# A change to a kernel

A Trainium2 kernel in raw Bass. Each change is traced through the code before it is run; then its result is given, and at the end why.

## The inputs

From the reference program:

~~~python
D_MODEL = 1024
BATCH = 1
SEQ = 256
DEPTH = 2
RET_HEADS = 4
RET_DK = 128
RET_DV = 256
RET_QK = RET_HEADS * RET_DK
RET_V = RET_HEADS * RET_DV
RET_CHUNK = 128
ROPE_BASE = 10000.0
SB_HEADS = 8
SB_DH = 64
SB_W = SB_HEADS * SB_DH
SB_BLOCK = 128
FF = ((8 * D_MODEL + 3 * 256 - 1) // (3 * 256)) * 256
NORM_EPS = 1e-6
IN_SPLITS = (RET_QK, RET_QK, RET_V, RET_V, SB_W, SB_W, SB_W, D_MODEL, D_MODEL)
IN_COLS = sum(IN_SPLITS)
HEAD_DIM = 64
MLA_HEADS = 8
MLA_Q_RANK = 256
MLA_KV_RANK = 128
MLA_NOPE = 64
MLA_ROPE = 32
MLA_V = 64
DSA_HEADS = 4
IDX_HEADS = 8
IDX_DIM = 32
DSA_TOPK_MAX = 256
DIL_CONFIGS = ((128, 1), (512, 4), (2048, 16))
DIL_HEADS = 4
MIX_WIDTH = (MLA_HEADS + DSA_HEADS + DIL_HEADS) * HEAD_DIM
ROPE_THETA = 500000.0
ROT_HEAD_DIMS = HEAD_DIM // 4
ROT_IDX_DIMS = IDX_DIM // 4
Q_BLOCK = 128
N_GROUPS = 4
EXPERTS_PER_GROUP = 8
TOP_K_IN_GROUP = 2
EXPERT_HIDDEN = 256
DEEPNORM_ALPHA = (2.0 * DEPTH) ** 0.25
DEEPNORM_BETA = (8.0 * DEPTH) ** -0.25
def setup_inputs(seed=0):
    out = dict(first_inputs(seed))
    for name, value in second_inputs(seed + 1).items():
        if name != "x":
            out[name + "_2"] = value
    return out
def setup_inputs(seed=0):
    import zlib
    import numpy as np
    out = dict(_drawn_inputs(seed))
    spreads = {}
    factors = {'mla_q_norm_2': 8.0,
     'mla_kv_norm_2': 7.293,
     'router_group_b_2': 7.055,
     'router_expert_b_2': 6.209}
    for name, (base, spread) in spreads.items():
        noise = np.random.default_rng([zlib.crc32(name.encode()), seed]).standard_normal(out[name].shape)
        drawn = base * np.exp(spread * noise) if base else spread * noise
        out[name] = __import__('jax').numpy.asarray(drawn.astype(out[name].dtype))
    for name, factor in factors.items():
        out[name] = (out[name] * factor).astype(out[name].dtype)
    return out
~~~

## The kernel

This version passes the check below. Parts that the changes do not touch are left out, as marked.

~~~python
from contextlib import ExitStack
import concourse.bass as bass
import numpy as np
from concourse import mybir
F32 = mybir.dt.float32
F32R = mybir.dt.float32r
BF16 = mybir.dt.bfloat16
I32 = mybir.dt.int32
U32 = mybir.dt.uint32
ALU = mybir.AluOpType
ACT = mybir.ActivationFunctionType
AX_X = mybir.AxisListType.X
P = 128
LAYERS = 2
SEQ = 256
TT = SEQ // P
D = 1024
KT = D // P
BANKS = 8
RING = 6
HIGH = 3
EXPERT_SLOTS = 12
KINDS = ("gate", "up", "down")
UNIT = 2048
EPS = 1e-6
# ... lines 26 to 28 left out
FF = 2816
PAIRS = FF // (2 * P)
# ... lines 31 to 34 left out
TRI = SEQ + P
HM, NOPE, ROPE, VM = 8, 64, 32, 64
QR, KVR = 256, 128
HD = 64
HI, DI = 8, 32
HX = 4
# ... lines 41 to 61 left out
    def __init__(self, seq, after=None):
        self.start = {} if after is None else {r: after.end(r) for r in set(after.start) | set(after.per)}
        self.per, self.place = {}, {}
        for key, r in seq:
# ... lines 66 to 71 left out
    def before(self, key, layer, more=0):
# ... lines 73 to 78 left out
    def __init__(self, sem, per, start=0):
        self.sem, self.per, self.start = sem, per, start
    def at(self, layer, k):
        return layer * self.per + (self.start + k)
# ... lines 83 to 143 left out
    order = ["C", "A", "B", "q0", "q1", "uq", "ukv", "k0", "k1", "v0", "v1"]
# ... lines 145 to 155 left out
    half = DK // 2
# ... lines 157 to 163 left out
        for j0, i0, n, at in ((0, 0, SEQ, 0), (P, P, P, SEQ)):
# ... lines 165 to 168 left out
    for _, half in ROT.values():
# ... lines 170 to 187 left out
def build(nc, src, out, debug=None):
    banks = mixer_banks()
    units = mixer_units()
# ... lines 191 to 193 left out
    with ctx:
        def sb(name, shape, dt=F32):
            return ctx.enter_context(nc.sbuf_tensor(name, shape, dt))
        def sem(name):
            return ctx.enter_context(nc.semaphore(name))
        def signal(name, per, start=0):
            return Signal(sem(name), per, start)
# ... lines 201 to 209 left out
        def split(view, of_twins=None):
            for name, first, n, of in of_twins or twins:
                reach = sum((count - 1) * step for step, count in [list(d) for d in view.ap][1:])
                if name == view.tensor.name and first <= view.offset and view.offset + reach < first + n:
                    return bass.AP(of, view.offset - first, [[n, P]] + [list(d) for d in view.ap][1:])
            assert view.tensor.dtype == F32R
            return view
        ring, at = sb_split("ring", [P, RING, UNIT])
        twin(ring, at, 0, RING * UNIT)
        ident = sb("ident", [P, P])
        suffix = sb("suffix", [P, P])
        ones = sb("ones", [P, P])
        minus_half = sb("minus_half", [P, 4])
        lstat = sb("lstat", [P, 3, 4])
        H = sb("H", [P, TT, D])
        xn, at = sb_split("xn", [P, TT, D])
        twin(xn, at, 0, TT * D)
        T8, at = sb_split("T8", [P, KT, SEQ])
        twin(T8, at, 0, KT * SEQ)
        T8low = xn.rearrange("p t (k n) -> p (t k) n", n=SEQ)
        high, at = sb_split("high", [P, HIGH, UNIT])
        twin(high, at, 0, HIGH * UNIT)
        gains = sb("gains", [P, 2, KT])
        stat = sb("stat", [P, 8])
# ... lines 234 to 265 left out
        gfinal = carve(D)
# ... lines 267 to 280 left out
        rg = carve(TT, D)
        gr = carve(TT, D)
        gs = carve(TT, D)
# ... lines 284 to 294 left out
        guT = retT[:, 4:8, :]
        guTlow = retTlow[:, 0:4, :]
# ... lines 297 to 302 left out
        before = carve(P)
# ... lines 304 to 381 left out
        filled = [sem(f"filled{b}") for b in range(BANKS)]
        landed = [sem(f"landed{s}") for s in range(EXPERT_SLOTS)]
        unit_read = signal("unit_read", len(CHUNKS) + 3 + 1 + 3 + 2 * PAIRS - 1)
        high_done = signal("high_done", len(units.place))
        low_done = signal("low_done", len(units.place))
# ... lines 387 to 403 stand in the diff
        rotated = signal("rotated", 4)
# ... lines 405 to 429 left out
        ret_gated = signal("ret_gated", 2)
        rT_act = signal("rT_act", 4)
        rT_dve = signal("rT_dve", 4)
        ret_out = signal("ret_out", 4)
        sb_gated = signal("sb_gated", 4)
        merged = signal("merged", 4)
        mT_act = signal("mT_act", 4)
        mT_dve = signal("mT_dve", 4)
        g_silu = signal("g_silu", 2 * PAIRS)
        gu_mul = signal("gu_mul", 2 * PAIRS)
        gu_high = signal("gu_high", 2 * PAIRS)
        gu_done = signal("gu_done", 2 * PAIRS)
# ... lines 442 to 446 left out
        x_ready = signal("x_ready", 4, TT)
# ... lines 448 to 519 left out
        def bank_of(key):
            return ps[:, banks[key], :]
# ... lines 522 to 524 left out
        for kp in range(4):
# ... lines 526 to 549 left out
        for kp in range(4):
# ... lines 551 to 559 left out
        for by, signal_ in ((BY_ACT, u_act), ([c for c, _, _ in CHUNKS2 if c not in BY_ACT], u_dve)):
# ... lines 561 to 583 left out
        order = list(units.place)
# ... lines 585 to 590 left out
        units_per_step = order.index(("gate", 4)) - order.index(("gate", 2))
        def released(key, l, step=0):
            if key in said_at:
                return unit_read.sem, unit_read.at(l, said_at[key]) + step * said_per_step
            name, u = key
            fill = {"up": ("gu", 2 * u + 1), "down": ("ffn", 3), "w_ret_o": ("ret", 3), "w_sb_o": ("sb", 3),
                    "w_out": ("wo", 3)}.get(name, (name, 1))
            return filled[banks[fill]], banks.before(fill, l) + 1 + step
# ... lines 599 to 605 left out
        def released2(key, l):
            name = key[0]
            if name in KINDS:
                fill = ("gu", 0, key[2]) if name != "down" else ("yg", 0, key[2], 1)
                return filled[banks2[fill]], in_pass(fill, l, key[1]) + 1
            if key in said2_at:
                return unit_read2.sem, unit_read2.at(l, said2_at[key])
            fill = {"uq": ("uq", 3), "ukv": ("ukv", 3), "w_o_2": ("wo", 3)}.get(name, (name, 1))
# ... lines 614 to 624 stand in the diff
            nc.vector.wait_ge(high_done.sem, high_done.at(l, n + 1) + step * units_per_step)
            slot = ring[:, units[order[n]], :]
            nc.vector.tensor_tensor(split(slot), slot, split(high[:, n % HIGH, :]),
                                    ALU.subtract).then_inc(low_done.sem, 1)
        def high_part2(n, l):
            key = split2[n]
            nc.scalar.wait_ge(landed[units2[key]], (units2.before(key, l) + 1) * 16)
            if n >= HIGH:
                nc.scalar.wait_ge(*released2(split2[n - HIGH], l))
            nc.scalar.activation(split(high[:, n % HIGH, 0:used(key)]), ring[:, units2[key], 0:used(key)],
                                 ACT.Copy).then_inc(high2_done.sem, 1)
        def low_part2(n, l):
            nc.vector.wait_ge(high2_done.sem, high2_done.at(l, n + 1))
            slot = ring[:, units2[split2[n]], 0:used(split2[n])]
            nc.vector.tensor_tensor(split(slot), slot, split(high[:, n % HIGH, 0:used(split2[n])]),
                                    ALU.subtract).then_inc(low2_done.sem, 1)
        def product3(acc, stationary, moving, start, stop, of=split):
            (sh, sl), (mh, ml) = [tuple(of(a) for a in pair) for pair in (stationary, moving)]
            nc.tensor.matmul(acc, sh, mh, start=start, stop=False)
            nc.tensor.matmul(acc, sh, ml, start=False, stop=False)
            return nc.tensor.matmul(acc, sl, mh, start=False, stop=stop)
# ... lines 646 to 656 left out
        def _(sp_):
            col = dict(CHUNKS)
            def source(key, l):
# ... lines 660 to 663 left out
                if name in ("gate", "up"):
                    w = src["w_gate_up"].rearrange("l (p k) n -> (l p) k n", k=KT)
                    first = (name == "up") * FF
# ... lines 667 to 677 left out
            def wait_released(key, l):
                sp_.wait_ge(*released(key, l))
            def on_all(row):
                return row.rearrange("(a d) -> a d", a=1).to_broadcast([P, row.shape[0]])
            table_small = [(freq[:, 0, :], src["c_freq"]), (freq[:, 1, :], src["c_sign"]),
# ... lines 683 to 689 stand in the diff
                    sp_.wait_ge(nT_dve.sem, nT_dve.at(l, 0))
# ... lines 691 to 698 stand in the diff
                    if l == 0 and n == RING:
                        for to, of in table_small:
                            sp_.dma_start(to, of, allow_slow_non_contiguous=True).then_inc(first_in, 16)
                    slot = units[key]
                    if n >= RING:
                        wait_released(order[n - RING], l)
# ... lines 705 to 707 left out
                    sp_.dma_start(into(key), source(key, l)).then_inc(landed[slot], 16)
# ... lines 709 to 738 left out
            def into2(key, width=None):
                name = key[0]
                if name in KINDS:
                    slot = expert_slots(name, key[2], key[3])
                    slot = slot if name == "down" else slot[:, KINDS.index(name), :]
                else:
                    slot = ring[:, units2[key], :]
# ... lines 746 to 755 left out
            for l in range(LAYERS):
                for n, key in enumerate(dense):
                    slot = units2[key]
# ... lines 759 to 811 left out
            sp_.wait_ge(x_ready.sem, x_ready.at(LAYERS, 0))
            sp_.dma_start(out.rearrange("b (t p) d -> (b p) t d", p=P), H[:]).then_inc(out_done, 16)
            sp_.wait_ge(out_done, 16)
        @block.tensor
        def _(pe):
            def claim(key, l, more=0):
                old = held_before(banks, key)
                if old is not None:
# ... lines 820 to 828 stand in the diff
                return T8[:, k, cols], T8low[:, k, cols]
            def keep_running(acc, n):
                for _ in range(n):
                    nc.tensor.matmul(acc, ones[:].bitcast(BF16)[:, 0:P],
                                     ones[:].bitcast(BF16).unsqueeze(1).to_broadcast([P, 2, 2 * P]),
# ... lines 834 to 843 stand in the diff
                                          start=(u == 0 and k == 0), stop=(u == 1 and k == 3))
                        if u == 1:
                            mm.then_inc(filled[banks[(c, t)]], 1)
                    if u == 0:
                        mm.then_inc(unit_read.sem, 1)
            def project_turned(c, l):
                for u in range(2):
                    w = weights((c, u), l)
                    for b in range(2):
                        acc = claim((c, b), l) if u == 0 else bank_of((c, b))
                        for j in range(2):
                            cols = slice((2 * b + j) * P, (2 * b + j + 1) * P)
# ... lines 856 to 858 left out
                        if u == 1:
                            mm.then_inc(filled[banks[(c, b)]], 1)
                    if u == 0:
                        mm.then_inc(unit_read.sem, 1)
            def turn(key, a, b, l):
                acc = claim(key, l)
                for j, block_ in enumerate((a, b)):
                    for t in range(TT):
# ... lines 867 to 875 stand in the diff
                    turn((name, b), lambda t: qk[:, which, t, 2 * b * P:(2 * b + 1) * P],
                         lambda t: qk[:, which, t, (2 * b + 1) * P:(2 * b + 2) * P], l)
            def triangle(key, kt_, qt_, l):
                acc = claim(key, l)
                nc.tensor.matmul(acc[:, 0:SEQ], kt_[:, 0:P], qt_, start=True, stop=True)
                nc.tensor.matmul(acc[:, SEQ:TRI], kt_[:, P:SEQ], qt_[:, P:SEQ], start=True,
                                 stop=True).then_inc(filled[banks[key]], 1)
# ... lines 883 to 900 left out
            def retention_out(h, l):
# ... lines 902 to 906 left out
                nc.tensor.matmul(acc[:, DV:2 * DV], ST[:, h, SEQ:TRI], v[1], start=False,
                                 stop=True).then_inc(filled[banks[("ro", h)]], 1)
            def output_product(name, w_name, aT, n_units, l, ready, per_unit):
# ... lines 910 to 926 stand in the diff
                for name, at in (("gate", 0), ("up", SEQ)):
                    w = weights((name, p), l, step)
                    for j in range(2):
                        key = ("gu", 2 * p + j)
                        acc = claim(key, l, step * 4) if name == "gate" else bank_of(key)
                        for k in range(KT):
                            if first and name == "gate" and j == 0:
                                pe.wait_ge(nT_dve.sem, nT_dve.at(l, 8 + k + 1))
                            mm = product3(acc[:, at:at + SEQ], [a[:, k, j * P:(j + 1) * P] for a in w], X(k),
                                          start=(k == 0), stop=(k == KT - 1))
                        if name == "up":
                            mm.then_inc(filled[banks[key]], 1)
                    if name == "gate":
# ... lines 940 to 965 stand in the diff
                project_turned("sk", l)
# ... lines 967 to 995 left out
                for kp in range(4):
                    turn(("rT", kp), lambda t: retn[:, t, 2 * kp * P:(2 * kp + 1) * P],
# ... lines 998 to 1010 stand in the diff
                down(0, l, 0, begin=True)
                with pe.Fori(0, (PAIRS - 3) // 2) as it:
# ... lines 1013 to 1150 left out
            for l in range(LAYERS):
# ... lines 1152 to 1244 left out
                def moe_pass(pass_):
# ... lines 1246 to 1326 left out
                    first = pass_ == 0
# ... lines 1328 to 1375 left out
        def _(act):
            def content(key, l, more=0):
# ... lines 1378 to 1389 stand in the diff
                                             scale=gains[:, w, 2 * kp + j:2 * kp + j + 1]).then_inc(nT_act.sem, 1)
            def leave(key, l, to, signal_, scale=1.0):
                nc.scalar.activation(to, content(key, l), ACT.Copy, scale=scale).then_inc(signal_.sem, 1)
            def leave_high(key, l, to, signal_):
                nc.scalar.activation(split(to), content(key, l)[:, 0:to.shape[1]],
# ... lines 1395 to 1410 stand in the diff
                        leave((name, b), l, flat(to[:, 2 * b:2 * b + 2, :]), sqk_in, scale)
                    high_parts(*{"sq": (8, 9), "sk": (10, 11)}[name])
# ... lines 1413 to 1470 left out
                for t in range(TT):
                    nc.scalar.activation(gs[:, t, :], gs[:, t, :], ACT.Sigmoid).then_inc(gates.sem, 1)
                high_parts(29, 33)
                for kp in range(4):
# ... lines 1475 to 1482 stand in the diff
                        if i >= 4:
                            act.wait_ge(gu_mul.sem, gu_mul.at(l, i - 3) + step * 4)
                        nc.scalar.activation(silu_g[:, i % 4, :], acc[:, 0:SEQ], ACT.Silu).then_inc(g_silu.sem, 1)
                first = order.index(("gate", 2))
# ... lines 1487 to 1490 left out
                with act.Fori(0, (PAIRS - 3) // 2) as it:
                    for p in (2, 3):
                        for n in range(3):
                            high_part(first + 1 + 3 * (p - 2) + n, l, it)
# ... lines 1495 to 1500 stand in the diff
                return bank2(key)
            def leave2(key, l, to, signal_, rows=P, width=512, scale=1.0, at=0):
                acc = content2(key, l)[0:rows, at:at + width]
                nc.scalar.activation(to, acc, ACT.Copy, scale=scale).then_inc(signal_.sem, 1)
# ... lines 1505 to 1511 left out
            for l in range(LAYERS):
# ... lines 1513 to 1522 left out
                for n, (lo, hi) in enumerate(((0, 256), (256, 384))):
                    for t in range(TT):
                        nc.scalar.activation(relu[:, t, lo:hi], U[:, t, lo:hi], ACT.Square,
                                             accum_out=lstat[:, 0, 2 * n + t:2 * n + t + 1]).then_inc(latent_sq.sem, 1)
# ... lines 1527 to 1620 left out
                def more_passes(done):
                    with act.If(passes <= done):
                        skip_pass(PASSES - done)
                    with act.Else():
                        moe_pass(done)
                        if done + 1 < PASSES:
                            more_passes(done + 1)
                more_passes(1)
        @block.vector
        def _(dve):
# ... lines 1631 to 1647 stand in the diff
                        if j == 0:
                            dve.wait_ge(nT_act.sem, nT_act.at(l, 8 * w + k + 2))
                        nc.vector.scalar_tensor_tensor(out=split(T8low[:, k, :]),
                                                       in0=acc[:, j * SEQ:(j + 1) * SEQ],
                                                       scalar=gains[:, w, k:k + 1], in1=split(T8[:, k, :]), op0=ALU.mult,
                                                       op1=ALU.subtract).then_inc(nT_dve.sem, 1)
# ... lines 1654 to 1672 left out
                                        ALU.mult).then_inc(rotated.sem, 1)
            def flat(a):
# ... lines 1675 to 1683 stand in the diff
                c1 = 6.28125
                c2 = float(np.float32(np.round((two_pi - c1) * 2 ** 20) / 2 ** 20))
# ... lines 1686 to 1705 left out
            def signs():
                dve.wait_ge(table_done, 3)
                for t in range(TT):
                    nc.vector.tensor_tensor(rotation[1][:, t, :], rotation[1][:, t, :], freq[:, 1, :],
                                            ALU.mult).then_inc(table_step, 1)
                dve.wait_ge(table_step, N_ANGLES + TT)
            for l in range(LAYERS):
                def low_parts(first, last):
# ... lines 1714 to 1721 stand in the diff
                for which, name in enumerate(("rq", "rk")):
                    low_parts(*((3, 3), (4, 5))[which])
# ... lines 1724 to 1735 left out
                for h in range(HS + 1):
# ... lines 1737 to 1741 left out
                    if h >= 1:
                        g = h - 1
                        dve.wait_ge(ln_done.sem, ln_done.at(l, g + 1))
                        nc.vector.scalar_tensor_tensor(out=sp[:, g, :], in0=z[:, g, :], scalar=0.0,
                                                       in1=lnt[:, g % 2, :], op0=ALU.max,
                                                       op1=ALU.add).then_inc(sp_done.sem, 1)
                    if h == 3:
                        low_part(14, l)
                    if h == 6:
# ... lines 1751 to 1756 stand in the diff
                    if h < HR:
                        acc = content(("ro", h), l)
# ... lines 1759 to 1802 left out
                for i in range(4):
                    t, cols = i // 2, slice(i % 2 * 512, (i % 2 + 1) * 512)
                    nc.vector.tensor_tensor(xn[:, t, cols], content(("ret", i), l), gr[:, t, cols],
                                            ALU.mult).then_inc(ret_out.sem, 1)
                low_parts(32, 33)
                for i in range(4):
# ... lines 1809 to 1835 stand in the diff
                            dve.wait_ge(gu_done.sem, gu_done.at(l, i - 3) + step * 4)
                        dve.wait_ge(g_silu.sem, g_silu.at(l, i + 1) + step * 4)
                        nc.vector.tensor_tensor(gu_full[:, i % 4, :], bank_of(("gu", i))[:, SEQ:2 * SEQ],
                                                silu_g[:, i % 4, :], ALU.mult).then_inc(gu_mul.sem, 1)
                first = order.index(("gate", 2))
# ... lines 1841 to 1844 left out
                with dve.Fori(0, (PAIRS - 3) // 2) as it:
                    for p in (2, 3):
                        for n in range(3):
                            low_part(first + 1 + 3 * (p - 2) + n, l, it)
# ... lines 1849 to 1860 stand in the diff
            def leave2(key, l, to, signal_, rows=P, width=512):
# ... lines 1862 to 1875 left out
            for l in range(LAYERS):
# ... lines 1877 to 1926 left out
                for h in range(HI):
# ... lines 1928 to 1930 left out
                    for t, (lo, hi) in enumerate(((0, P), (P, TRI))):
# ... lines 1932 to 1934 left out
                        else:
                            last = nc.vector.scalar_tensor_tensor(out=score[:, lo:hi], in0=relu[:, h % 2, lo:hi],
# ... lines 1937 to 2074 left out
                for t in range(TT):
                    last = nc.vector.scalar_tensor_tensor(
# ... lines 2077 to 2087 left out
                def make_picks(four, pass_):
                    dve.wait_ge(rank_ready.sem, rank_ready.at(l, 1) + pass_)
                    for t in range(TT):
                        last = nc.vector.scalar_tensor_tensor(
# ... lines 2092 to 2114 left out
                def moe_pass(pass_):
# ... lines 2116 to 2145 left out
                    for d in range(DUOS):
# ... lines 2147 to 2158 left out
                        for half in range(2):
                            cols = slice(half * 512, (half + 1) * 512)
# ... lines 2161 to 2167 left out
                    for i in range(4):
                        t, cols = i // 2, slice(i % 2 * 512, (i % 2 + 1) * 512)
# ... lines 2170 to 2187 left out
                def more_passes(done):
# ... lines 2189 to 2191 left out
                    with dve.Else():
                        moe_pass(done)
                        if done + 1 < PASSES:
                            more_passes(done + 1)
                        else:
                            second_norm(PASSES)
                more_passes(1)
# ... lines 2199 to 2206 stand in the diff
                nc.gpsimd.affine_select(out=blocks, in_=blocks, pattern=[[0, 2], [1, P]], compare_op=ALU.is_gt,
                                        fill=0.0, base=0, channel_multiplier=-1).then_inc(signal_.sem, 1)
            pool.wait_ge(const_set, 1)
            inverse_rms(0, 0)
            for l in range(LAYERS):
# ... lines 2212 to 2219 left out
                for h in range(HR):
                    wait_apart(pool, head_var.sem, head_var.at(l, h + 1))
                    nc.gpsimd.tensor_scalar(rstd[:, h, :], mv[:, h, :, 1], EPS, None, ALU.add).then_inc(pool_step, 1)
                    pool.wait_ge(pool_step, h + 1)
                    nc.gpsimd.tensor_tensor(rstd[:, h, :], rstd[:, h, :], minus_half[:, 0:2],
                                            ALU.pow).then_inc(head_rstd.sem, 1)
                for h in range(HS):
                    causal(h, w_exp, w_masked, l)
                for i in (0, 2):
                    t, cols = i // 2, slice(i % 2 * 512, (i % 2 + 1) * 512)
                    pool.wait_ge(ret_out.sem, ret_out.at(l, i + 1))
                    pool.wait_ge(sb_gated.sem, sb_gated.at(l, i + 1))
                    nc.gpsimd.tensor_tensor(xn[:, t, cols], xn[:, t, cols], gs[:, t, cols],
                                            ALU.add).then_inc(merged.sem, 1)
                inverse_rms(l, 1)
                def split_product(i, step):
                    if i >= 4:
                        pool.wait_ge(unit_read.sem, unit_read.at(l, said_at["down", (i - 4) // 2])
                                     + step * said_per_step)
                    wait_apart(pool, gu_mul.sem, gu_mul.at(l, i + 1) + step * 4)
                    nc.gpsimd.tensor_copy(split(guT[:, i % 4, :]), gu_full[:, i % 4, :]).then_inc(gu_high.sem, 1)
                    pool.wait_ge(gu_high.sem, gu_high.at(l, i + 1) + step * 4)
                    nc.gpsimd.tensor_tensor(split(guTlow[:, i % 4, :]), gu_full[:, i % 4, :], split(guT[:, i % 4, :]),
                                            ALU.subtract).then_inc(gu_done.sem, 1)
# ... lines 2244 to 2308 left out
    src = {name: nc.dram_tensor(f"in_{name}", a.shape, mybir.dt.from_np(a.dtype), kind="ExternalInput").ap()
           for name, a in arrays.items()}
# ... lines 2311 to 2314 left out
~~~

## The check

Each version is built for the chip and then run in the instruction-level simulator with its race detector on. The run must end, and the outputs must be finite and agree with the reference within bounds. A version can fail by a data race, a semaphore race, a deadlock, NaN or inf, wrong values, a read of memory that it has not written, or a refusal by the build. The simulator fills memory that was never written with NaN and refuses most reads of bytes that still belong to an earlier tile.

## Change 1, to the kernel above

~~~diff
--- before.py
+++ after.py
@@ -387,17 +387,19 @@
         first_in = sem("first_in")
         ident_in = sem("ident_in")
         const_in = sem("const_in")
-        x_in = sem("x_in")
+        x_in = [sem(f"x_in{t}") for t in range(TT)]
+        first_high = sem("first_high")
+        first_low = sem("first_low")
         out_done = sem("out_done")
         const_set = sem("const_set")
         dve_step = sem("dve_step")
         act_step = sem("act_step")
         pool_step = sem("pool_step")
-        h_added = signal("h_added", 8, 3)
-        sumsq = signal("sumsq", 4)
+        h_added = signal("h_added", 8, 4)
+        sumsq = signal("sumsq", 8)
         gains_in = signal("gains_in", 32)
-        meansq = signal("meansq", 2)
-        rms = signal("rms", 2)
+        meansq = signal("meansq", 4)
+        rms = signal("rms", 4)
         xn_done = signal("xn_done", 4)
         nT_act = signal("nT_act", 16)
         nT_dve = signal("nT_dve", 16)
@@ -614,11 +616,25 @@
             return filled[banks2[fill]], banks2.before(fill, l) + 1
         def used(key):
             return 4 * COL2[key[0]][1] if key[0] in COL2 else UNIT
+        def first_high_part():
+            nc.scalar.wait_ge(landed[units[order[0]]], 16)
+            for n, done in enumerate((first_high, high_done.sem)):
+                cols = slice(n * UNIT // 2, (n + 1) * UNIT // 2)
+                nc.scalar.activation(split(high[:, 0, cols]), ring[:, units[order[0]], cols],
+                                     ACT.Copy).then_inc(done, 1)
+        def first_low_part():
+            for n, (ready, done) in enumerate(((first_high, first_low), (high_done.sem, low_done.sem))):
+                cols = slice(n * UNIT // 2, (n + 1) * UNIT // 2)
+                nc.vector.wait_ge(ready, 1)
+                slot = ring[:, units[order[0]], cols]
+                nc.vector.tensor_tensor(split(slot), slot, split(high[:, 0, cols]), ALU.subtract).then_inc(done, 1)
         def high_part(n, l, step=0):
             key = order[n]
             nc.scalar.wait_ge(landed[units[key]], (units.before(key, l) + 1 + step) * 16)
             if n >= HIGH:
                 nc.scalar.wait_ge(*released(order[n - HIGH], l, step))
+            elif l > 0:
+                nc.scalar.wait_ge(*released(order[n - HIGH], l - 1))
             nc.scalar.activation(split(high[:, n % HIGH, :]), ring[:, units[key], :],
                                  ACT.Copy).then_inc(high_done.sem, 1)
         def low_part(n, l, step=0):
@@ -683,7 +699,10 @@
                            (pos_i[:], src["positions_2"].rearrange("b (t p) -> p (b t)", p=P))]
             small = [(rope1, src["c_rope"]), (decay, src["c_decay"]), (suffix[:], src["c_suffix"]),
                      (gfinal, on_all(src["norm_final"]))]
-            sp_.dma_start(H[:], src["x"].rearrange("b (t p) d -> (b p) t d", p=P)).then_inc(x_in, 16)
+            for t in range(TT):
+                sp_.dma_start(H[:, t, :], src["x"].rearrange("b (t p) d -> (b p) t d", p=P)[:, t, :]).then_inc(x_in[t], 16)
+                if t == 0:
+                    sp_.dma_start(ident[:], src["c_ident"]).then_inc(ident_in, 16)
             for l in range(LAYERS):
                 if l > 0:
                     sp_.wait_ge(nT_act.sem, nT_act.at(l, 0))
@@ -691,8 +710,6 @@
                 for w, g in enumerate(("norm_mix", "norm_ffn")):
                     sp_.dma_start(gains[:, w, :], src[g][l].rearrange("(p k) -> p k", k=KT)).then_inc(gains_in.sem, 16)
                 for n, key in enumerate(order):
-                    if l == 0 and n == 1:
-                        sp_.dma_start(ident[:], src["c_ident"]).then_inc(ident_in, 16)
                     if l == 0 and n == 3:
                         for to, of in small:
                             sp_.dma_start(to, of, allow_slow_non_contiguous=True).then_inc(const_in, 16)
@@ -820,9 +837,12 @@
                     signal_, k = bank_read[old]
                     pe.wait_ge(signal_.sem, signal_.at(l, k) + more)
                 return bank_of(key)
-            def weights(key, l, step=0):
+            def weights(key, l, step=0, in_halves=False):
                 n = order.index(key)
-                pe.wait_ge(low_done.sem, low_done.at(l, n + 1) + step * units_per_step)
+                if in_halves:
+                    pe.wait_ge(first_low, 1)
+                else:
+                    pe.wait_ge(low_done.sem, low_done.at(l, n + 1) + step * units_per_step)
                 k = 8 if key[0] in ("gate", "up") else 4 if key[0] in dict(CHUNKS) else 2
                 return [a.rearrange("p (k n) -> p k n", k=k) for a in (high[:, n % HIGH, :], ring[:, units[key], :])]
             def X(k, cols=slice(None)):
@@ -834,10 +854,13 @@
                                      start=True, stop=True)
             def project(c, l, piece=None):
                 for u in range(2):
-                    w = weights((c, u), l)
+                    in_halves = piece is not None and l == 0 and u == 0
+                    w = weights((c, u), l, in_halves=in_halves)
                     for t in range(TT):
                         acc = claim((c, t), l) if u == 0 else bank_of((c, t))
                         for k in range(4):
+                            if in_halves and t == 0 and k == 2:
+                                pe.wait_ge(low_done.sem, 1)
                             if piece is not None and t == 0:
                                 pe.wait_ge(nT_dve.sem, nT_dve.at(l, piece + 4 * u + k + 1))
                             mm = product3(acc, X(4 * u + k, slice(t * P, (t + 1) * P)), [a[:, k, :] for a in w],
@@ -867,9 +890,14 @@
                         mm = nc.tensor.transpose(acc[:, j * SEQ + t * P:j * SEQ + (t + 1) * P], block_(t), ident[:])
                 mm.then_inc(filled[banks[key]], 1)
             def turn_norm(name, l, k0):
-                pe.wait_ge(xn_done.sem, xn_done.at(l, k0 + 2))
-                for kp in range(4):
-                    turn((name, kp), lambda t: xn[:, t, 2 * kp::8], lambda t: xn[:, t, 2 * kp + 1::8], l)
+                for t in range(TT):
+                    pe.wait_ge(xn_done.sem, xn_done.at(l, k0 + t + 1))
+                    for k in range(KT):
+                        acc = claim((name, k // 2), l) if t == 0 and k % 2 == 0 else bank_of((name, k // 2))
+                        mm = nc.tensor.transpose(acc[:, k % 2 * SEQ + t * P:k % 2 * SEQ + (t + 1) * P],
+                                                 xn[:, t, k::8], ident[:])
+                        if t == TT - 1 and k % 2 == 1:
+                            mm.then_inc(filled[banks[(name, k // 2)]], 1)
             def turn_heads(name, which, l):
                 pe.wait_ge(roped.sem, roped.at(l, 2 * which + 2))
                 for b in range(2):
@@ -910,17 +938,18 @@
                 for u in range(n_units):
                     w = weights((w_name, u), l)
                     pe.wait_ge(ready.sem, ready.at(l, per_unit * (u + 1)))
-                    for j in range(2):
-                        for i in range(4):
-                            t, half = divmod(i, 2)
-                            if u == 0 and j == 0:
-                                claim((name, i), l)
-                            last = u == n_units - 1 and j == 1
-                            mm = product3(bank_of((name, i)), [a[:, 2 * u + j, t * P:(t + 1) * P] for a in aT],
-                                          [a[:, j, half * 512:(half + 1) * 512] for a in w],
-                                          start=(u == 0 and j == 0), stop=last)
-                            if last:
-                                mm.then_inc(filled[banks[(name, i)]], 1)
+                    by_j = [(j, i) for j in range(2) for i in range(4)]
+                    by_bank = [(j, i) for i in range(4) for j in range(2)]
+                    for j, i in by_bank if u == n_units - 1 else by_j:
+                        t, half = divmod(i, 2)
+                        if u == 0 and j == 0:
+                            claim((name, i), l)
+                        last = u == n_units - 1 and j == 1
+                        mm = product3(bank_of((name, i)), [a[:, 2 * u + j, t * P:(t + 1) * P] for a in aT],
+                                      [a[:, j, half * 512:(half + 1) * 512] for a in w],
+                                      start=(u == 0 and j == 0), stop=last)
+                        if last:
+                            mm.then_inc(filled[banks[(name, i)]], 1)
                     if u < n_units - 1:
                         mm.then_inc(unit_read.sem, 1)
             def gate_up(p, l, step, first=False):
@@ -940,26 +969,32 @@
                         mm.then_inc(unit_read.sem, 1)
             def down(p, l, step, begin=False, end=False):
                 w = weights(("down", p), l, step)
-                for j in range(2):
+                by_j = [(j, i) for j in range(2) for i in range(4)]
+                by_bank = [(j, i) for i in range(4) for j in range(2)]
+                for j, i in by_bank if end else by_j:
                     tile = 2 * p + j
-                    pe.wait_ge(gu_done.sem, gu_done.at(l, tile + 1) + step * 4)
-                    for i in range(4):
-                        t, half = divmod(i, 2)
-                        if begin and j == 0:
-                            claim(("ffn", i), l)
-                        mm = product3(bank_of(("ffn", i)),
-                                      [a[:, tile % 4, t * P:(t + 1) * P] for a in (guT, guTlow)],
-                                      [a[:, j, half * 512:(half + 1) * 512] for a in w],
-                                      start=(begin and j == 0), stop=(end and j == 1))
-                        if end and j == 1:
-                            mm.then_inc(filled[banks[("ffn", i)]], 1)
+                    if i == 0:
+                        pe.wait_ge(gu_done.sem, gu_done.at(l, tile + 1) + step * 4)
+                    t, half = divmod(i, 2)
+                    if begin and j == 0:
+                        claim(("ffn", i), l)
+                    mm = product3(bank_of(("ffn", i)),
+                                  [a[:, tile % 4, t * P:(t + 1) * P] for a in (guT, guTlow)],
+                                  [a[:, j, half * 512:(half + 1) * 512] for a in w],
+                                  start=(begin and j == 0), stop=(end and j == 1))
+                    if end and j == 1:
+                        mm.then_inc(filled[banks[("ffn", i)]], 1)
                 if not end:
                     mm.then_inc(unit_read.sem, 1)
-            pe.wait_ge(ident_in, 16)
             pe.wait_ge(const_set, 1)
             for l in range(LAYERS):
-                keep_running(bank_of(("gu", 2 * PAIRS - 1)), 18)
+                keep_running(bank_of(("gu", 2 * PAIRS - 1)), 18 if l == 0 else 6)
+                if l == 0:
+                    pe.wait_ge(ident_in, 16)
+                pe.wait_ge(h_added.sem, h_added.at(l, 0))
                 turn_norm("nT", l, 0)
+                if l == 0:
+                    keep_running(bank_of(("gu", 2 * PAIRS - 1)), 6)
                 project("rq", l, piece=0)
                 project("rk", l)
                 project_turned("sq", l)
@@ -998,13 +1033,18 @@
                          lambda t: retn[:, t, (2 * kp + 1) * P:(2 * kp + 2) * P], l)
                 output_product("ret", "w_ret_o", (retT, retTlow), 4, l, rT_dve, 1)
                 output_product("sb", "w_sb_o", (sbT, sbTlow), 2, l, sbT_in, 2)
-                keep_running(claim(("mT", 0), l), 10)
-                pe.wait_ge(merged.sem, merged.at(l, 4))
-                for kp in range(4):
-                    turn(("mT", kp), lambda t: xn[:, t, 2 * kp * P:(2 * kp + 1) * P],
-                         lambda t: xn[:, t, (2 * kp + 1) * P:(2 * kp + 2) * P], l)
+                for t in range(TT):
+                    pe.wait_ge(merged.sem, merged.at(l, 2 * t + 2))
+                    for k in range(KT):
+                        acc = claim(("mT", k // 2), l) if t == 0 and k % 2 == 0 else bank_of(("mT", k // 2))
+                        mm = nc.tensor.transpose(acc[:, k % 2 * SEQ + t * P:k % 2 * SEQ + (t + 1) * P],
+                                                 xn[:, t, k * P:(k + 1) * P], ident[:])
+                        if t == TT - 1 and k % 2 == 1:
+                            mm.then_inc(filled[banks[("mT", k // 2)]], 1)
+                    if t == 0:
+                        keep_running(bank_of(("sb", 0)), 3)
                 output_product("wo", "w_out", (T8, T8low), 4, l, mT_dve, 1)
-                keep_running(bank_of(("mT", 3)), 16)
+                keep_running(bank_of(("mT", 3)), 6)
                 turn_norm("nT2", l, 2)
                 gate_up(0, l, 0, first=True)
                 gate_up(1, l, 0)
@@ -1378,12 +1418,13 @@
                 act.wait_ge(filled[banks[key]], banks.before(key, l, more) + 1)
                 return bank_of(key)
             def square_sums(l, k0):
-                for t in range(TT):
-                    act.wait_ge(h_added.sem, h_added.at(l, 2 * k0 - 2 + 2 * t))
-                    nc.scalar.activation(xn[:, t, :], H[:, t, :], ACT.Square,
-                                         accum_out=stat[:, t:t + 1]).then_inc(sumsq.sem, 1)
-            def norm_turned(name, l, w):
-                for kp in range(4):
+                for i in range(4):
+                    t, cols = i // 2, slice(i % 2 * 512, (i % 2 + 1) * 512)
+                    act.wait_ge(h_added.sem, h_added.at(l, 2 * k0 - 3 + i))
+                    nc.scalar.activation(rg[:, t, cols], H[:, t, cols], ACT.Square, scale=D ** -0.5,
+                                         accum_out=stat[:, i:i + 1]).then_inc(sumsq.sem, 1)
+            def norm_turned(name, l, w, first=0, last=3):
+                for kp in range(first, last + 1):
                     acc = content((name, kp), l)
                     for j in range(2):
                         nc.scalar.activation(split(T8[:, 2 * kp + j, :]), acc[:, j * SEQ:(j + 1) * SEQ], ACT.Copy,
@@ -1395,16 +1436,19 @@
                                      ACT.Copy).then_inc(signal_.sem, 1)
             def flat(a):
                 return a.rearrange("p a n -> p (a n)")
-            act.wait_ge(x_in, 16)
             square_sums(0, 0)
             for l in range(LAYERS):
                 def high_parts(first, last):
                     for n in range(first, last + 1):
                         high_part(n, l)
                 act.sem_clear(act_step)
-                high_parts(0, 1)
                 act.wait_ge(gains_in.sem, gains_in.at(l, 32))
-                norm_turned("nT", l, 0)
+                norm_turned("nT", l, 0, 0, 0)
+                if l == 0:
+                    first_high_part()
+                norm_turned("nT", l, 0, 1, 3)
+                if l == 0:
+                    high_parts(1, 1)
                 high_parts(2, 7)
                 for name, to, scale in (("sq", sqT, DS ** -0.5), ("sk", skT, 1.0)):
                     for b in range(2):
@@ -1475,8 +1519,8 @@
                     leave_high(("mT", kp), l, flat(T8[:, 2 * kp:2 * kp + 2, :]), mT_act)
                 high_parts(34, 37)
                 square_sums(l, 2)
+                norm_turned("nT2", l, 1)
                 high_parts(38, 38)
-                norm_turned("nT2", l, 1)
                 def gate(p, step):
                     for i in (2 * p, 2 * p + 1):
                         acc = content(("gu", i), l, step)
@@ -1495,6 +1539,9 @@
                         gate(p, it)
                 high_parts(len(order) - 3, len(order) - 1)
                 gate(PAIRS - 1, 0)
+                if l + 1 < LAYERS:
+                    high_part(0, l + 1)
+                    high_part(1, l + 1)
                 square_sums(l + 1, 0)
             def content2(key, l):
                 act.wait_ge(filled[banks2[key]], banks2.before(key, l) + 1)
@@ -1631,17 +1678,28 @@
             def content(key, l, more=0):
                 dve.wait_ge(filled[banks[key]], banks.before(key, l, more) + 1)
                 return bank_of(key)
-            def normalise(l, k0):
-                dve.wait_ge(sumsq.sem, sumsq.at(l, k0 + 2))
-                nc.vector.tensor_scalar(stat[:, 2:4], stat[:, 0:2], 1.0 / D, EPS, ALU.mult,
-                                        ALU.add).then_inc(meansq.sem, 1)
-                dve.wait_ge(rms.sem, rms.at(l, k0 // 2 + 1))
-                for t in range(TT):
-                    nc.vector.tensor_scalar(xn[:, t, :], H[:, t, :], stat[:, 4 + t:5 + t], None,
-                                            ALU.mult).then_inc(xn_done.sem, 1)
+            def mean_square(l, n, t):
+                dve.wait_ge(sumsq.sem, sumsq.at(l, 4 * n + 2 * t + 2))
+                nc.vector.scalar_tensor_tensor(out=stat[:, 4 + t:5 + t], in0=stat[:, 2 * t:2 * t + 1], scalar=EPS,
+                                               in1=stat[:, 2 * t + 1:2 * t + 2], op0=ALU.add,
+                                               op1=ALU.add).then_inc(meansq.sem, 1)
+            def normalise(l, n, t):
+                dve.wait_ge(rms.sem, rms.at(l, 2 * n + t + 1))
+                nc.vector.tensor_scalar(xn[:, t, :], H[:, t, :], stat[:, 6 + t:7 + t], None,
+                                        ALU.mult).then_inc(xn_done.sem, 1)
+            def add_half(name, i, l):
+                t, cols = i // 2, slice(i % 2 * 512, (i % 2 + 1) * 512)
+                nc.vector.tensor_tensor(H[:, t, cols], content((name, i), l), H[:, t, cols],
+                                        ALU.add).then_inc(h_added.sem, 1)
+            def add_to_h(name, l, at, n):
+                for i in range(3):
+                    add_half(name, i, l)
+                mean_square(at, n, 0)
+                add_half(name, 3, l)
             def norm_turned(name, l, w):
-                content((name, 3), l)
                 for kp in range(4):
+                    if kp == 2:
+                        content((name, 3), l)
                     acc = content((name, kp), l)
                     for j in range(2):
                         k = 2 * kp + j
@@ -1675,9 +1733,12 @@
                 return a.rearrange("p a n -> p (a n)")
             nc.vector.memset(ones[:], 1.0)
             nc.vector.memset(minus_half[:], -0.5).then_inc(const_set, 1)
-            dve.wait_ge(x_in, 16)
-            dve.sem_inc(h_added.sem, 3)
-            normalise(0, 0)
+            for t in range(TT):
+                dve.wait_ge(x_in[t], 16)
+                dve.sem_inc(h_added.sem, 2)
+            for t in range(TT):
+                mean_square(0, 0, t)
+                normalise(0, 0, t)
             def angles():
                 dve.wait_ge(first_in, N_FIRST * 16)
                 two_pi = 2 * np.pi
@@ -1714,8 +1775,9 @@
                     for n in range(first, last + 1):
                         low_part(n, l)
                 dve.sem_clear(dve_step)
-                low_parts(0, 0)
                 dve.wait_ge(gains_in.sem, gains_in.at(l, 32))
+                if l == 0:
+                    first_low_part()
                 norm_turned("nT", l, 0)
                 low_parts(1, 2)
                 dve.wait_ge(const_in, N_CONST * 16)
@@ -1751,6 +1813,8 @@
                         low_part(15, l)
                 for t in range(TT):
                     leave(("rg0", t), l, rg[:, t, 0:512], rg_in)
+                if l == 0:
+                    signs()
                 low_parts(16, 17)
                 steps = 0
                 for h in range(HR + 1):
@@ -1809,27 +1873,23 @@
                     t, cols = i // 2, slice(i % 2 * 512, (i % 2 + 1) * 512)
                     nc.vector.tensor_tensor(gs[:, t, cols], content(("sb", i), l), gs[:, t, cols],
                                             ALU.mult).then_inc(sb_gated.sem, 1)
-                for t in range(TT):
-                    dve.wait_ge(ret_out.sem, ret_out.at(l, 2 * t + 2))
-                    dve.wait_ge(sb_gated.sem, sb_gated.at(l, 2 * t + 2))
-                    nc.vector.tensor_tensor(xn[:, t, 512:D], xn[:, t, 512:D], gs[:, t, 512:D],
-                                            ALU.add).then_inc(merged.sem, 1)
-                content(("mT", 3), l)
+                    if i % 2 == 1:
+                        dve.wait_ge(ret_out.sem, ret_out.at(l, i + 1))
+                        dve.wait_ge(sb_gated.sem, sb_gated.at(l, i + 1))
+                        nc.vector.tensor_tensor(xn[:, t, cols], xn[:, t, cols], gs[:, t, cols],
+                                                ALU.add).then_inc(merged.sem, 1)
                 for kp in range(4):
+                    if kp == 2:
+                        content(("mT", 3), l)
                     leave_low(("mT", kp), l, flat(T8low[:, 2 * kp:2 * kp + 2, :]),
                               flat(T8[:, 2 * kp:2 * kp + 2, :]), mT_act, kp + 1, mT_dve)
-                low_parts(34, 37)
-                if l == 0:
-                    signs()
-                def add_to_h(name):
-                    for i in range(4):
-                        t, cols = i // 2, slice(i % 2 * 512, (i % 2 + 1) * 512)
-                        nc.vector.tensor_tensor(H[:, t, cols], content((name, i), l), H[:, t, cols],
-                                                ALU.add).then_inc(h_added.sem, 1)
-                add_to_h("wo")
-                normalise(l, 2)
+                low_parts(34, 36)
+                add_to_h("wo", l, l, 1)
+                normalise(l, 1, 0)
+                mean_square(l, 1, 1)
+                normalise(l, 1, 1)
                 norm_turned("nT2", l, 1)
-                low_parts(38, 38)
+                low_parts(37, 38)
                 def gate_times_up(p, step):
                     for i in (2 * p, 2 * p + 1):
                         if i >= 4:
@@ -1849,12 +1909,21 @@
                         gate_times_up(p, it)
                 low_parts(len(order) - 3, len(order) - 1)
                 gate_times_up(PAIRS - 1, 0)
-                add_to_h("ffn")
-                dve.wait_ge(h_added.sem, h_added.at(l + 1, 0))
-                normalise(l + 1, 0)
-            dve.wait_ge(xn_done.sem, xn_done.at(LAYERS, 2))
-            for t in range(TT):
-                nc.vector.tensor_tensor(H[:, t, :], xn[:, t, :], gfinal, ALU.mult).then_inc(x_ready.sem, 1)
+                if l + 1 < LAYERS:
+                    low_part(0, l + 1)
+                add_to_h("ffn", l, l + 1, 0)
+                if l + 1 < LAYERS:
+                    normalise(l + 1, 0, 0)
+                    mean_square(l + 1, 0, 1)
+                    normalise(l + 1, 0, 1)
+            def last_norm(t):
+                dve.wait_ge(rms.sem, rms.at(LAYERS, t + 1))
+                nc.vector.scalar_tensor_tensor(out=H[:, t, :], in0=H[:, t, :], scalar=stat[:, 6 + t:7 + t],
+                                               in1=gfinal, op0=ALU.mult, op1=ALU.mult).then_inc(x_ready.sem, 1)
+            dve.wait_ge(h_added.sem, h_added.at(LAYERS, 0))
+            last_norm(0)
+            mean_square(LAYERS, 0, 1)
+            last_norm(1)
             def content2(key, l):
                 dve.wait_ge(filled[banks2[key]], banks2.before(key, l) + 1)
                 return bank2(key)
@@ -2199,8 +2268,10 @@
         @block.gpsimd
         def _(pool):
             def inverse_rms(l, n):
-                pool.wait_ge(meansq.sem, meansq.at(l, n + 1))
-                nc.gpsimd.tensor_tensor(stat[:, 4:6], stat[:, 2:4], minus_half[:, 0:2], ALU.pow).then_inc(rms.sem, 1)
+                for t in range(TT):
+                    pool.wait_ge(meansq.sem, meansq.at(l, 2 * n + t + 1))
+                    nc.gpsimd.tensor_tensor(stat[:, 6 + t:7 + t], stat[:, 4 + t:5 + t], minus_half[:, 0:1],
+                                            ALU.pow).then_inc(rms.sem, 1)
             def causal(h, wait, signal_, l):
                 wait_apart(pool, wait.sem, wait.at(l, h + 1))
                 blocks = sp[:, h, :].rearrange("p (a n) -> p a n", n=P)[:, 0:3:2, :]
~~~

### Trace

1. The hunks, in order.
- Semaphores: `x_in` becomes one per t. `first_high` and `first_low` are new. `h_added` starts at 4, `sumsq` is 8 per layer, `meansq` and `rms` are 4.
- Part helpers: `first_high_part` and `first_low_part` split unit 0 in halves. `high_part` gains a wait when l > 0 and n < HIGH.
- SP: H is loaded in two DMAs, with `ident` between them.
- PE: `weights`/`project` take halves, `turn_norm` goes t by t, and `output_product`/`down` go bank by bank at the end. Warm-ups are moved. The `mT` turn goes t by t on `merged.at(l, 2 * t + 2)`, with warm-ups in `("sb", 0)`.
- ACT: squares are done in four pieces, into `rg` and `stat[:, 0:4]`. High parts are reordered, and parts 0 and 1 of the next layer come early.
- DVE: `mean_square`, `normalise` per t, `add_half`, `last_norm`, merges inside the `sb` loop, `signs()` earlier, low parts moved.
- Pool: `inverse_rms` works per t on `stat` columns 4 to 7.

2. Do the `h_added` counts hold? DVE adds 2 per x tile, 4 in all. `square_sums(0, 0)` waits 4-3+i = 1, 2, 3, 4. The first two concern H tile 0 and are met after `x_in[0]`. In layer 0 the `wo` adds give 5..8, and `square_sums(0, 2)` waits 4+1+i = 5..8. The `ffn` adds give 9..12, and `square_sums(1, 0)` waits 12-3+i = 9..12. At the end the total is 20 = `h_added.at(2, 0)`. DVE alone increments this semaphore, in order. Closed.

3. The statistics chain. `mean_square(l, n, t)` waits `sumsq.at(l, 4n+2t+2)`: 2, 4, then 6, 8. It reads stat columns 2t and 2t+1 and writes 4+t. Pool waits `meansq.at(l, 2n+t+1)` and writes 6+t, and DVE waits `rms.at(l, 2n+t+1)`. Scale `D ** -0.5` inside Square gives the 1/D factor, and EPS is added once. The scalar operands taken from `stat` are [P, 1] fp32. In `add_to_h` the mean square of t=0 comes after three adds; ACT needs only the first two for it. Pool does t=0, then t=1, matching DVE. No cycle. The last norm waits for `rms` 2*4+1, reads H after the squares of that tile, and multiplies by `gfinal` itself. Closed.

4. Halves of unit 0. ACT increments `first_high`, then `high_done`; DVE mirrors this with `first_low` and `low_done`. Each counter of units still gets exactly one for n=0. PE takes k = 0, 1 (columns 0..1023) after `first_low` and waits `low_done` 1 at k=2. ACT issues the halves after `norm_turned` kp 0. This needs the PE turn, which needs `xn_done`, and DVE issued that earlier. Closed.

5. Early parts of the next layer. `order[n - HIGH]` for n=0 is the third last key. Slot 0 of `high` is reused rightly if the number of units divides by 3. Splits of 512 columns give 13 chunks, so 26 units, plus 4+2+4 and 33, is 69, and 69 = 3*23. ACT does parts 0 and 1 at the end of layer 0 and starts at 2 in layer 1. DVE does 0 early and 1, 2 after the turn. Counts stay in order. The landed DMA of unit 0 in layer 1 comes after `nT_act.at(1, 0)` = 16 and its DVE twin, both reached long before. Closed.

6. T8low aliases xn: k = 0..3 lie in tile 0, k = 4..7 in tile 1. Can DVE overwrite xn before PE reads it? `content((name, 3), l)` now waits only at kp 2. The fill of kp 0 is incremented at t=1, k=1, after all eight transposes of tile 0. The Trainium skill's tensor engine page says matmuls complete in program order, and a PE transpose is a matmul. So tile 0 is read before kp 0 is filled, and kp 2 waits for the last transpose of tile 1. Closed for `nT`, `nT2` and `mT`.

7. Last-unit loops by bank: i runs 0..3 with j 0, 1 inside. Each bank still gets one start at the first unit and one stop. `down` waits `gu_done` for both tiles at i=0. Closed.

8. The `mT` turn. PE waits:
`pe.wait_ge(merged.sem, merged.at(l, 2 * t + 2))`, so at l=0 it waits 2, then 4. Who increments `merged`? Pool, for i in (0, 2):
`nc.gpsimd.tensor_tensor(xn[:, t, cols], ..., gs[:, t, cols], ALU.add).then_inc(merged.sem, 1)`
and DVE, for i = 1 and 3:
`nc.vector.tensor_tensor(xn[:, t, cols], ..., ALU.add).then_inc(merged.sem, 1)`.
The value 2 is meant to be Pool i=0 and DVE i=1. Can other pairs reach it?

9. Pair Pool 0 and Pool 2: Pool i=2 waits `sb_gated.at(l, 3)`. DVE issues that third gate after its merge of i=1, and the skill gives VectorE a strict FIFO queue. This pair is held back by DVE.

10. Pair DVE 1 and DVE 3: before the merge of i=3, DVE waits
`dve.wait_ge(ret_out.sem, ret_out.at(l, i + 1))` and `dve.wait_ge(sb_gated.sem, sb_gated.at(l, i + 1))`, both its own counters, plus `content(("sb", 3), l)` from PE. PE fills `sb` banks without waiting for Pool's merge. Nothing in this path names `merged` or any Pool result of i=0. So DVE can reach 2 alone while Pool's add on xn[:, 0, 0:512] is unfinished. PE would then transpose xn tile 0 before columns 0..511 are merged. The old wait was only for `merged.at(l, 4)`, the full count of both engines, where the mix did not matter. For t=1 the full 4 is waited, so that wait is sound. The first is not: its threshold can be met by different increments.

11. Does another wait on PE cover it? Between `output_product("sb", ...)` and the first transpose stand only this wait and `claim(("mT", 0), l)`, which waits for a reader of a PSUM bank, not for Pool's write of xn. `sb` and `ret` banks are read by DVE. Nothing closes the gap. On a usual schedule Pool's add starts after `sb_gated` 1 and DVE still has three gates and a merge to go, so values would often come out right; a detector that checks which increments can meet a wait still has its case.

12. The remaining places. `keep_running` into `("sb", 0)` after the t=0 turn, and into the last `gu` bank after `turn_norm`, depends on `mixer_banks`, which is left out. `signs()` comes earlier and waits `table_done` 3, whose increments are left out. The squares write `rg`, whose later aliases are partly left out. No finding rests on these.

13. Weighing: steps 2 to 7 close. Step 10 is the only fault the lines show: two engines increment `merged` with no order between Pool i=0 and DVE i=3, and PE waits for a partial count. It arises in layer 0. The forecast is a semaphore race on `merged`, with a data race on xn as its consequence.

Verdict before the run: it fails with a semaphore race (chance of passing: 13 in 100).

### Result

The version failed with a semaphore race.

~~~text
SemaphoreRace: DVE (I-20737) increments semaphore 174:merged from 3 to 4 and is not ordered after PE (I-3392)'s wait for it >= 2, which can be met by Pool (I-25020) (incremented it to 1) and also by this update: on hardware the wait may pass after either.
~~~

## Trying a fix

Step 10 found it: the message's DVE update of `merged` from 3 to 4 is the merge of i=3, Pool's update to 1 is i=0, and PE's wait for 2 is t=0. That last DVE update must follow both intended increments; one DVE wait supplies this.

~~~diff
--- before.py
+++ after.py
@@ -1875,4 +1875,6 @@
                                             ALU.mult).then_inc(sb_gated.sem, 1)
                     if i % 2 == 1:
+                        if i == 3:
+                            dve.wait_ge(merged.sem, merged.at(l, 2))
                         dve.wait_ge(ret_out.sem, ret_out.at(l, i + 1))
                         dve.wait_ge(sb_gated.sem, sb_gated.at(l, i + 1))
~~~

Before its merge of i=3, DVE now needs Pool i=0 and its own i=1, so PE's count of 2 has one meaning. Pool i=2 already follows both through `sb_gated` 3. Pool i=0 needs only the first gate and first `ret_out`, so no cycle appears; counts and semaphores stay unchanged. The remaining risk is a second fault in the large change, likely in left-out bank or alias lines. Chance of passing: 77 in 100.

The patched version passed the check.

The run confirms the cure: DVE's last merge now follows both increments that PE's count of 2 means, though it was not run on a chip. It gives up overlap of that merge with Pool's i=0 add. The forecast's "follows both through `sb_gated` 3" is half true: Pool's own order supplies i=0. "Needs only" omits Pool's earlier `causal` work. The remaining risk was a guess at left-out lines.

## Why change 1 failed

The rule the detector applies here, where every increment of `merged` is 1: an increment that a wait did not count must be ordered after that wait, or after the increments it counted. Before the change PE waited for `merged.at(l, 4)`, the full count of both engines, so no mixture could meet it early. On a chip the engines run independently, so PE could transpose an unmerged half and give wrong values: possible harm, by timing, not run.

The trace in hindsight. Step 10 decided it, and step 9 rightly excluded the two Pool increments.

Step 11's "DVE still has three gates and a merge to go" stops short of the second increment. After `sb_gated` 1, DVE has the gates i=1, 2, 3 and two merges, i=1 and i=3, before that increment lands.

Step 5's reuse of the `high` slots across layers and step 12's `keep_running` banks, `signs()` and `rg` aliases rested partly on left-out lines. The patched version keeps these lines, so its pass settles those doubts for the simulator only.

To carry over. When a wait asks for a partial count of a semaphore fed by more than one engine, as after a wait for the full count is split, list every set of increments that can reach that value. Unless order excludes all but the intended set, add that order or give each engine its own semaphore.
